# A change to a kernel

A Trainium2 kernel in raw Bass. Each change is traced through the code before it is run; then its result is given, and at the end why.

## The inputs

From the reference program:

~~~python
D_MODEL = 1024
BATCH = 1
SEQ = 256
DEPTH = 1
MLA_HEADS = 16
MLA_Q_RANK = 256
MLA_KV_RANK = 256
MLA_NOPE_DIM = 64
MLA_ROPE_DIM = 32
MLA_QK_DIM = MLA_NOPE_DIM + MLA_ROPE_DIM
MLA_V_DIM = D_MODEL // MLA_HEADS
ROPE_THETA = 10000.0
DIFF_HEADS = 8
DIFF_QK_DIM = 64
DIFF_V_DIM = D_MODEL // DIFF_HEADS
N_EXPERTS = 16
CAPACITY_FACTOR = 2
EXPERT_FF = 2 * D_MODEL
Q_BLOCK = 128
EPS = 1e-6
IN_COLS = (
    MLA_Q_RANK,
    MLA_KV_RANK,
    MLA_ROPE_DIM,
    DIFF_HEADS * 2 * DIFF_QK_DIM,
    DIFF_HEADS * 2 * DIFF_QK_DIM,
    DIFF_HEADS * DIFF_V_DIM,
    D_MODEL,
    D_MODEL,
)
IN_WIDTH = sum(IN_COLS)
HEAD_DIM = 64
CONV_HEADS = 4
ATTN_HEADS = 8
SGU_HEADS = 4
CONV_W = CONV_HEADS * HEAD_DIM
ATTN_W = ATTN_HEADS * HEAD_DIM
SGU_W = SGU_HEADS * HEAD_DIM
D_MIX = CONV_W + ATTN_W + SGU_W
D_IN_PROJ = 3 * CONV_W + 3 * ATTN_W + 2 * SGU_W
CONV_WIDTH = 3
CHUNK = 128
D_FF = 4 * D_MODEL
PLE_DIM = 256
_drawn_inputs = setup_inputs
def setup_inputs(seed=0):
    out = dict(first_inputs(seed))
    for name, value in second_inputs(seed + 1).items():
        if name != "x":
            out[name + "_2"] = value
    return out
def setup_inputs(seed=0):
    import zlib
    import numpy as np
    out = dict(_drawn_inputs(seed))
    spreads = {}
    factors = {'b_gate': 6.916,
     'mla_q_norm_w': 8.0,
     'mla_kv_norm_w': 8.0,
     'mla_q_hnorm_w': 8.0,
     'mla_k_hnorm_w': 8.0,
     'diff_q_hnorm_w': 3.999,
     'diff_k_hnorm_w': 4.744,
     'diff_lambda': 4.988,
     'diff_subln_w': 4.263,
     'ffn_norm_w': 3.595,
     'q_norm_g_2': 112.314,
     'k_norm_g_2': 200.0,
     'sgu_norm_g_2': 42.639,
     'sgu_b_2': 32.473,
     'norm3_g_2': 200.0,
     'norm2_g_2': 6.393,
     'p_2': 4.335,
     'w_ple_gate_2': 6.155,
     'w_ple_proj_2': 4.344}
    for name, (base, spread) in spreads.items():
        noise = np.random.default_rng([zlib.crc32(name.encode()), seed]).standard_normal(out[name].shape)
        drawn = base * np.exp(spread * noise) if base else spread * noise
        out[name] = __import__('jax').numpy.asarray(drawn.astype(out[name].dtype))
    for name, factor in factors.items():
        out[name] = (out[name] * factor).astype(out[name].dtype)
    return out
~~~

## The kernel

This version passes the check below. Parts that the changes do not touch are left out, as marked.

~~~python
from contextlib import ExitStack
import math
import concourse.bass as bass
import concourse.mybir as mybir
F32 = mybir.dt.float32
F32R = mybir.dt.float32r
I32 = mybir.dt.int32
ALU = mybir.AluOpType
ACT = mybir.ActivationFunctionType
AX = mybir.AxisListType.X
P = 128
T = 256
HALVES = T // P
D = 1024
KT = D // P
EPS = 1e-6
HEADS, QK, NOPE, ROPE, VD = 16, 96, 64, 32, 64
HR = ROPE // 2
RANK = 256
RT = RANK // P
C_COLS = 2 * RANK + ROPE
THETA = 10000.0
DHEADS, DQK, DV = 8, 64, 128
LAM_INIT = 0.8 - 0.6 * math.exp(-0.3 * 0)
EXPERTS, CAP, FF = 16, 32, 2048
FCOL = FF // 4
DCOL = D // 4
CONV, CONVW = 256, 3
SHEADS, SHD = 8, 64
SATT = SHEADS * SHD
SGU, SG = 256, 4
DFF = 4096
PLE = 256
SLOTS, SLOT = 16, 2048
OWN_SLOTS = 8
EXPERT_CHUNKS = 3 * KT
PAIR = 2
assert PAIR * EXPERT_CHUNKS % SLOTS == 0
DENSE_SLOTS = 5
WBUFS = OWN_SLOTS - DENSE_SLOTS
SBUF_BASE = 16512
VEC_ROWS = [("attn_norm_w", 8), ("mla_q_norm_w", 2), ("mla_kv_norm_w", 2), ("ffn_norm_w", 8), ("norm1_g_2", 8),
            ("norm2_g_2", 8), ("norm3_g_2", 8), ("conv_w_2", 6), ("sgu_b_2", 4), ("diff_q_hnorm_w", 1),
            ("diff_k_hnorm_w", 1)]
VEC = {}
for _name, _rows in VEC_ROWS:
    VEC[_name] = sum(r for _, r in VEC_ROWS[:len(VEC)])
NVEC = sum(r for _, r in VEC_ROWS)
ROW_VECS = [("mla_q_hnorm_w", QK), ("mla_k_hnorm_w", QK),
            ("diff_subln_w", DV), ("q_norm_g_2", SHD), ("k_norm_g_2", SHD), ("sgu_norm_g_2", SGU),
            ("diff_lambda", 4 * DQK)]
ROW = {}
for _name, _n in ROW_VECS:
    ROW[_name] = sum(n for _, n in ROW_VECS[:len(ROW)])
NROW = sum(n for _, n in ROW_VECS)
INV_FREQ = [1.0 / THETA ** (2 * i / ROPE) for i in range(HR)]
TWO_PI_PARTS = (6.28125, 0.0019350051879882812, 3.0199157663446332e-07)
ROUND = 1.5 * 2.0 ** 23
PI_BELOW = 3.1415925
RSQRT_MAGIC = float(0x5F3759DF)
def hybrid_blocks(nc, t):
    ctx = ExitStack()
    with ctx:
        used = [SBUF_BASE]
        def sb(name, shape, dt=F32):
            v = nc.alloc_sbuf_tensor_at(name, shape, dt, offset=used[0]).ap()
            used[0] += (math.prod(shape[1:]) * 4 + 31) // 32 * 32
            return v
        def sem(name):
            return ctx.enter_context(nc.semaphore(name))
# ... lines 71 to 93 left out
        ps = ctx.enter_context(nc.psum_tensor("ps", [P, 8, 512], F32))
        psf = ps[:, :, :].rearrange("p b n -> p (b n)")
        def at(off, *shape):
            n = math.prod(shape)
            v = arena[:, off:off + n]
            names = "abcd"[:len(shape)]
            if len(shape) > 1:
                v = v.rearrange(f"p ({' '.join(names)}) -> p {' '.join(names)}", **dict(zip(names, shape)))
            return v
        def split_at(name, off, *shape):
            return nc.alloc_sbuf_tensor_at(name, [P, *shape], F32R, offset=arena_at + off * 4).ap()
        K = 1024
        dq = at(0, HALVES, D)
# ... lines 107 to 111 left out
        ga = at(14 * K, HALVES, D)
        gb = at(16 * K, HALVES, D)
# ... lines 114 to 126 left out
        EXPERT_RING = 2 * K
# ... lines 128 to 156 left out
        SC = 384
# ... lines 158 to 167 left out
        sq = xn[:, :, :].rearrange("p h d -> p (h d)")
# ... lines 169 to 181 left out
        ss_o, rstd_o = stat[:, 272:288], stat[:, 288:304]
# ... lines 183 to 208 left out
        gate_in, gate_ready = sem("gate_in"), sem("gate_ready")
        hT_done, hT_evac, hS_done, hS_read = sem("hT_done"), sem("hT_evac"), sem("hS_done"), sem("hS_read")
        max_ready, exp_done, prob_ready = sem("max_ready"), sem("exp_done"), sem("prob_ready")
        hP_done, hP_evac, hO_done, hO_evac = sem("hP_done"), sem("hP_evac"), sem("hO_done"), sem("hO_evac")
        od_sums, od_root, od_ready, merged_ready = sem("od_sums"), sem("od_root"), sem("od_ready"), sem("merged_ready")
# ... lines 214 to 233 left out
        FIRST_BLOCK = [("c", "w_in", 0, C_COLS, D, "B"), ("dq", "w_in", C_COLS, D, D, "A"),
# ... lines 235 to 239 left out
        SECOND_BLOCK = [("qk2", "w_in_2", 768, 1024, D, "B"), ("v2", "w_in_2", 1792, 512, D, "A"),
# ... lines 241 to 253 left out
        def done(name):
            return TILE0[name] + TILES[name]
        def slot_buf(slot):
            return ring[:, slot, :] if slot < OWN_SLOTS else at(EXPERT_RING + (slot - OWN_SLOTS) * SLOT, SLOT)
        def slot_view(slot, cols):
            return slot_buf(slot)[:, 0:2 * cols].rearrange("p (k c) -> p k c", k=2)
        last_dense = [i % DENSE_SLOTS for i in range(n_first - DENSE_SLOTS, n_first)]
        EXPERT_SLOT = [8, 9, last_dense[0], 10, 11, 12, 13, 14, 15, *last_dense[1:], 5, 6, 7]
        assert sorted(EXPERT_SLOT) == list(range(SLOTS))
        def landed(i):
            return 16 * (i // DENSE_SLOTS + 1 + (0 if i < n_first else EXPERTS * EXPERT_CHUNKS // SLOTS))
        def expert_slot(j_e, k):
            return EXPERT_SLOT[(j_e * EXPERT_CHUNKS + k) % SLOTS]
        def expert_landed(j_e, k):
            slot = expert_slot(j_e, k)
            before = len(range(slot, n_first, DENSE_SLOTS)) if slot < DENSE_SLOTS else 0
            return 16 * (before + (j_e * EXPERT_CHUNKS + k) // SLOTS + 1)
        ALL_EXPERTS = SLOTS + EXPERTS * EXPERT_CHUNKS
        SET = {"A": 0, "B": 4}
        def pset(s, h, n=D):
            return psf[:, 512 * SET[s] + h * D:512 * SET[s] + h * D + n]
# ... lines 275 to 279 left out
            def load(i):
                slot = i % DENSE_SLOTS
                if i >= n_first and i - DENSE_SLOTS < n_first:
                    sp.wait_ge(chunk_used, ALL_EXPERTS - SLOTS + EXPERT_SLOT.index(slot) + 1)
                elif i >= DENSE_SLOTS:
                    sp.wait_ge(chunk_split, i - DENSE_SLOTS + 1)
                sp.dma_start(slot_view(slot, chunks[i].shape[2]), chunks[i]).then_inc(slot_loaded[slot], 16)
# ... lines 287 to 330 left out
        N_VEC = len(VEC_ROWS) + 2
        N_SMALL = len(ROW_VECS) + 5
        N_MASKS = 7
        STAGES = ["attn", "merge", "mix", "ff", "ple"]
        TRANSPOSED = ["attn", "merge", "ffn", "mix", "ff", "ple"]
        EVACS = ["c", "dq", "uq0", "uq1", "ukv0", "ukv1", "dk", "dv", "qk2"]
        def evacuated(name):
            return EVACS.index(name) + 1
        @block.gpsimd
        def _(pool):
            count = [0]
            def step(ins):
                count[0] += 1
                ins.then_inc(pool_step, 1)
                pool.wait_ge(pool_step, count[0])
            def mask(buf, fill_in, fill_out, op, pattern, mult):
                step(pool.memset(buf[:, :], fill_in))
                pool.affine_select(out=buf[:, :], in_=buf[:, :], compare_op=op, fill=fill_out, base=0,
                                   pattern=pattern, channel_multiplier=mult).then_inc(masks_ready, 1)
            def low_parts(name, k0=0, k1=None):
                cols = COLS[name]
                for kt in range(k0, TILES[name] if k1 is None else k1):
                    n = TILE0[name] + kt
                    w = slot_view(n // 2 % DENSE_SLOTS, cols)[:, n % 2, :]
                    buf = w_split[:, n % WBUFS, :, 0:cols]
                    pool.wait_ge(split_hi, n + 1)
                    ins = pool.tensor_tensor(buf[:, 1, :], w, buf[:, 0, :].bitcast(F32), ALU.subtract)
                    ins.then_inc(split_lo, 1)
                    if n % 2:
                        pool.wait_ge(split_lo, n + 1)
                        pool.sem_inc(chunk_split, 1)
# ... lines 362 to 376 left out
            step(pool.tensor_scalar(wl, wl, 1.0 - LAM_INIT, None, ALU.mult))
            pool.wait_ge(hO_evac, DHEADS)
            pool.wait_ge(sq_read, 5)
            for h in range(HALVES):
                pool.tensor_tensor(xn[:, h, :], dq[:, h, :], dq[:, h, :], ALU.mult).then_inc(od_sums, 1)
                low_parts("gate_b", 4 + h, 5 + h)
            pool.wait_ge(od_root, 1)
            for h in range(HALVES):
                od = dq[:, h, :].rearrange("p (n d) -> p n d", d=DV)
# ... lines 386 to 402 left out
        def _(act):
            def high_parts(name, k0=0, k1=None):
                cols = COLS[name]
                for kt in range(k0, TILES[name] if k1 is None else k1):
                    n = TILE0[name] + kt
                    i, slot = n // 2, n // 2 % DENSE_SLOTS
                    act.wait_ge(slot_loaded[slot], landed(i))
                    if n >= WBUFS:
                        act.wait_ge(tile_used, n - WBUFS + 1)
                    act.activation(w_split[:, n % WBUFS, 0, 0:cols], slot_view(slot, cols)[:, n % 2, :],
                                   ACT.Copy).then_inc(split_hi, 1)
            def square_half():
                act.activation(xn[:, 0, :], xs[:, 0, :], ACT.Square, accum_out=ss_x[:, 0:1]).then_inc(sq_act, 1)
            def scale_half(n):
                act.wait_ge(rstd_ready, n + 1)
                act.activation(xn[:, 0, :], xs[:, 0, :], ACT.Copy, scale=rstd_x[:, 0:1]).then_inc(xn_act, 1)
            def high_stage(s, base, weight):
                for kt in range(KT):
                    if kt % 2 == 0:
                        act.wait_ge(tr_done, 4 * TRANSPOSED.index(s) + kt // 2 + 1)
                    scale = vec[:, VEC[weight] + kt:VEC[weight] + kt + 1] if weight else 1.0
                    act.activation(hT_hi[:, kt, :], ps[:, base + kt // 2, (kt % 2) * T:(kt % 2 + 1) * T], ACT.Copy,
                                   scale=scale).then_inc(hi_ready, 1)
            def evac(name, *parts):
                act.wait_ge(tile_used, done(name))
                scale = rstd_0[:, 0:1] if name[0] in "cd" else rstd_x[:, 0:1] if name == "qk2" else 1.0
                src = pset(SETS[name], 0, COLS[name])
                for dst, cut in parts:
                    ins = act.activation(dst, cut(src), ACT.Copy, scale=scale)
                ins.then_inc(block_act, 1)
            def squares(n, src, dst):
                if n:
                    act.wait_ge(sq_read, n)
                act.activation(dst, src, ACT.Square).then_inc(sq_ready, 1)
            def whole(src):
                return src
# ... lines 439 to 443 left out
            high_parts("c", 3)
            high_parts("dq", 0, 3)
            act.wait_ge(rstd_ready, 1)
            evac("c", (c_sb[:, 0, :], whole))
            act.wait_ge(block_act, evacuated("c"))
            act.wait_ge(block_dve, evacuated("c"))
            for j in range(2):
                for h in range(HALVES):
                    act.activation(sq[:, (2 * j + h) * RANK:(2 * j + h + 1) * RANK], c_sb[:, h, j * RANK:(j + 1) * RANK], ACT.Square,
                                   accum_out=ss_c[:, 2 * j + h:2 * j + h + 1]).then_inc(c_sq, 1)
            for h in range(HALVES):
                act.activation(sq[:, D + h * ROPE:D + (h + 1) * ROPE], c_sb[:, h, 2 * RANK:C_COLS], ACT.Square,
                               accum_out=ss_kr[:, h:h + 1]).then_inc(c_sq, 1)
            high_parts("dq", 3)
            for j in range(2):
                act.wait_ge(cT_done, j + 1)
                for kt in range(RT):
                    w = VEC["mla_q_norm_w" if j == 0 else "mla_kv_norm_w"] + kt
                    act.activation(cT[0][:, j, kt, :], ps[:, 4 + j, kt * T:(kt + 1) * T], ACT.Copy,
                                   scale=vec[:, w:w + 1]).then_inc(cT_hi, 1)
            high_parts("uq0")
            high_parts("uq1", 0, 1)
            evac("dq", (dq[:, 0, :], whole))
            act.wait_ge(block_act, evacuated("dq"))
            act.wait_ge(block_dve, evacuated("dq"))
            act.wait_ge(c_norm, 4)
            squares(0, dq.rearrange("p h d -> p (h d)"), sq)
            high_parts("uq1", 1)
            act.wait_ge(lam_in, 1)
# ... lines 473 to 481 left out
            def kv_parts(h, i):
                heads = slice(i * HEADS // 2, (i + 1) * HEADS // 2)
                k_out = kf[:, h, :].rearrange("p (n d) -> p n d", d=QK)[:, heads, 0:NOPE]
                v_out = v1[:, h, :].rearrange("p (n d) -> p n d", d=VD)[:, heads, :]
                return ((k_out, lambda src: src.rearrange("p (n d) -> p n d", d=128)[:, :, 0:NOPE]),
                        (v_out, lambda src: src.rearrange("p (n d) -> p n d", d=128)[:, :, NOPE:128]))
# ... lines 488 to 491 left out
            act.wait_ge(block_dve, evacuated("ukv1"))
            squares(1, q[:, 0, :], sq[:, 0:HEADS * QK])
            high_parts("dk", 3, 5)
            squares(2, q[:, 1, :], sq[:, 0:HEADS * QK])
            high_parts("dk", 5, 7)
            squares(3, kf.rearrange("p h (n d) -> p (h n) d", d=QK)[:, :, 0:NOPE], sq.rearrange("p (n d) -> p n d", d=NOPE))
            high_parts("dk", 7)
            high_parts("dv", 0, 3)
            evac("dk", (dk[:, 0, :], whole))
            act.wait_ge(block_act, evacuated("dk"))
            act.wait_ge(block_dve, evacuated("dk"))
            squares(4, dk.rearrange("p h d -> p (h d)"), sq)
            high_parts("dv", 3)
            high_parts("gate_a", 0, 3)
            evac("dv", (dv[:, 0, :], whole))
            def diff_probs(u):
                act.wait_ge(hP_done, u + 1)
                if u >= 2:
                    act.wait_ge(hO_done, u - 1)
                act.activation(pt_sb[u % 2], ps[:, 7, :].rearrange("p (k t) -> p k t", k=2), ACT.Copy).then_inc(hP_evac, 1)
            def diff_output(u):
                act.wait_ge(hO_done, u + 1)
                act.activation(dq[:, :, u * DV:(u + 1) * DV], ps[:, 4, 0:T].rearrange("p (h d) -> p h d", h=2),
                               ACT.Copy).then_inc(hO_evac, 1)
            for i in range(DHEADS + 1):
                if i < DHEADS:
                    act.wait_ge(hT_done, i + 1)
                    if i >= 2:
                        act.wait_ge(hS_done, i - 1)
                    act.activation(qkT[i % 2][:, 0:T], ps[:, 4, 0:T], ACT.Copy, scale=qk_w)
                    act.activation(qkT[i % 2][:, T:2 * T], ps[:, 4, T:2 * T], ACT.Copy).then_inc(hT_evac, 1)
                if i + 3 < DHEADS:
                    high_parts("gate_a", i + 3, i + 4)
                if i == DHEADS:
                    high_parts("gate_b", 0, 2)
                if i >= 1:
                    u = i - 1
                    act.wait_ge(max_ready, u + 1)
                    for j in range(4):
                        e = act.activation(diff_scores[u % 3][:, j, :], diff_scores[u % 3][:, j, :], ACT.Exp,
                                           bias=mxn[u % 2][:, j:j + 1], accum_out=sums[u % 2][:, j:j + 1])
                    e.then_inc(exp_done, 1)
                if i >= 3:
                    diff_probs(i - 3)
                if i >= 4:
                    diff_output(i - 4)
            gate_b_at = {0: 2, 2: 3, 3: 4, 5: 5, 7: 6, 9: 7}
            for i in range(HEADS + 1):
                if i < HEADS:
                    u = DHEADS + i
                    act.wait_ge(hT_done, u + 1)
                    act.wait_ge(hS_done, u - 1)
                    act.activation(qkT[u % 2][0:QK, :], ps[0:QK, 4, :], ACT.Copy).then_inc(hT_evac, 1)
                if i in gate_b_at:
                    high_parts("gate_b", gate_b_at[i], gate_b_at[i] + 1)
                if i in (11, 13, 15):
                    high_parts("out", (i - 11) // 2, (i - 9) // 2)
                if i < 2:
                    diff_probs(DHEADS - 2 + i)
                if i >= 1:
                    u = DHEADS + i - 1
                    act.wait_ge(max_ready, u + 1)
                    act.wait_ge(hP_done, u - 1)
                    for h in range(HALVES):
                        e = act.activation(scores[u % 2][:, h, :], ps[:, 5, h * T:(h + 1) * T], ACT.Exp,
                                           bias=mxn[u % 2][:, h:h + 1], scale=QK ** -0.5, accum_out=sums[u % 2][:, h:h + 1])
                    e.then_inc(exp_done, 1)
                if i < 3:
                    diff_output(DHEADS - 3 + i)
                if i == 0:
                    act.wait_ge(gate_in, 2)
                    act.activation(ga, ga, ACT.Sigmoid).then_inc(gate_ready, 1)
                    act.dma_start(bgate, t["b_gate"][0, D:2 * D].partition_broadcast(P)).then_inc(gate_bias_loaded, 16)
            for h in range(HALVES):
                act.wait_ge(gate_in, 3 + h)
                act.activation(gb[:, h, :], gb[:, h, :], ACT.Sigmoid).then_inc(gate_ready, 1)
            high_stage("merge", 0, None)
            act.wait_ge(hP_done, DHEADS + HEADS)
            act.dma_start(sgu_in, t["sgu_w_2"][0].rearrange("g a b -> a g b")).then_inc(late_loaded, 16)
            act.dma_start(p_in, t["p_2"][0, 0].rearrange("(h p) d -> p h d", p=P)).then_inc(late_loaded, 16)
            high_parts("out", 3)
            act.wait_ge(x_ready, 1)
            square_half()
            for kt in (2, 3, 6, 7):
                act.wait_ge(tr_done, 4 * TRANSPOSED.index("ffn") + kt // 2 + 1)
                act.activation(hT_f[:, kt, :], ps[:, kt // 2, (kt % 2) * T:(kt % 2 + 1) * T], ACT.Copy,
                               scale=vec[:, VEC["ffn_norm_w"] + kt:VEC["ffn_norm_w"] + kt + 1]).then_inc(router_act, 1)
            scale_half(1)
            act.wait_ge(rmax_ready, 1)
            for h in range(HALVES):
                e = act.activation(logit[:, h, :], logit[:, h, :], ACT.Exp, bias=rmax[:, h:h + 1],
                                   accum_out=rsum[:, h:h + 1])
            e.then_inc(rexp_done, 1)
            act.wait_ge(logit_done, 1)
            act.wait_ge(xn_act, 1)
            act.wait_ge(xn_dve, 1)
            for h in range(HALVES):
                act.activation(xn_hi[:, h, :], xn[:, h, :], ACT.Copy).then_inc(xn_hi_ready, 1)
            act.wait_ge(pw_done, 2)
            act.activation(wsT, ps[:, 0, :].rearrange("p (g t) -> p g t", g=SG), ACT.Copy).then_inc(pw_raw, 1)
# ... lines 592 to 616 left out
            act.wait_ge(block_dve, evacuated("qk2"))
            act.activation(sq, qk2.rearrange("p h d -> p (h d)"), ACT.Square).then_inc(sq_ready, 1)
            high_parts("v2", 3)
            high_parts("conv", 0, 3)
# ... lines 621 to 623 left out
            def filling(p, first, n):
                for f in range(4 * p + 3 + first, 4 * p + 3 + first + n):
                    name = ("conv", "cuv", "out2")[f // KT]
                    high_parts(name, f % KT, f % KT + 1)
# ... lines 628 to 648 left out
            act.wait_ge(sq_read, 6)
            act.activation(sq[:, 0:HALVES * SGU], cv2.rearrange("p h d -> p (h d)"), ACT.Square).then_inc(sq_ready, 1)
            act.wait_ge(arg_ready, SHEADS // 2)
            act.activation(lb[1], lb[1], ACT.Exp).then_inc(w_exp, 1)
# ... lines 653 to 666 left out
            for b in range(4):
                act.wait_ge(tile_used, done(f"up{b}"))
                for j in range(4):
# ... lines 670 to 676 left out
                    act.activation(fT[0][:, 2 * k:2 * k + 2, :], f_r[k % 2].rearrange("p (c t) -> p c t", c=2),
                                   ACT.Square).then_inc(f_hi, 1)
                    following = f"up{b + 1}" if b < 3 else "down"
                    high_parts(following, 3 + j, 4 + j)
                if b < 3:
                    high_parts(following, 7)
                    high_parts(f"up{b + 2}" if b < 2 else "down", 0, 3)
            high_parts("down", 7)
            high_parts("gate2", 0, 3)
# ... lines 686 to 691 left out
            for h in range(HALVES):
                act.activation(gate2[:, h, :], pset(SETS["gate2"], h), ACT.Sigmoid, scale=rstd_x[:, h:h + 1]).then_inc(gate2_ready, 1)
        @block.vector
        def _(dve):
            count = [0]
            def step(ins):
                count[0] += 1
                ins.then_inc(dve_step, 1)
                dve.wait_ge(dve_step, count[0])
            def roots(ss, out, n, dim, ready=None):
                v, a, y = nw[0][:, 0:n], nw[1][:, 0:n], nw[2][:, 0:n]
                step(dve.tensor_scalar(v, ss, 1.0 / dim, EPS, ALU.mult, ALU.add))
                step(dve.tensor_scalar(a.bitcast(I32), v.bitcast(I32), 1, None, ALU.logical_shift_right))
                step(dve.tensor_scalar(y.bitcast(I32), a.bitcast(I32), -1.0, RSQRT_MAGIC, ALU.mult, ALU.add))
                step(dve.tensor_scalar(v, v, -0.5, None, ALU.mult))
                for k in range(3):
                    step(dve.tensor_tensor(a, y, y, ALU.mult))
                    step(dve.tensor_tensor(a, a, v, ALU.mult))
                    last = dve.scalar_tensor_tensor(out if k == 2 else y, a, 1.5, y, ALU.add, ALU.mult)
                    if k < 2 or ready is None:
                        step(last)
                last.then_inc(ready, 1) if ready is not None else None
            def square_half():
                step(dve.scalar_tensor_tensor(xn[:, 1, :], xs[:, 1, :], 1.0, xs[:, 1, :], ALU.mult, ALU.mult,
                                              accum_out=ss_x[:, 1:2]))
            def norm(n, scaled=True, squared=False):
                if not squared:
                    square_half()
                dve.wait_ge(sq_act, n + 1)
                roots(ss_x, rstd_x, 2, D, rstd_ready)
                dve.wait_ge(rstd_ready, n + 1)
                if scaled:
                    dve.tensor_scalar(xn[:, 1, :], xs[:, 1, :], rstd_x[:, 1:2], None, ALU.mult).then_inc(xn_dve, 1)
            def low_stage(s, base, weight):
                for kt in range(KT):
                    if kt % 2 == 0:
                        dve.wait_ge(hi_ready, KT * STAGES.index(s) + kt + 2)
                    src = ps[:, base + kt // 2, (kt % 2) * T:(kt % 2 + 1) * T]
                    scale = vec[:, VEC[weight] + kt:VEC[weight] + kt + 1] if weight else 1.0
                    dve.scalar_tensor_tensor(hT_lo[:, kt, :], src, scale, hT_hi[:, kt, :].bitcast(F32), ALU.mult,
                                             ALU.subtract).then_inc(lo_ready, 1)
            def evac(name, *parts):
                dve.wait_ge(tile_used, done(name))
                src = pset(SETS[name], 1, COLS[name])
                for dst, cut in parts:
                    if name[0] in "cd" or name == "qk2":
                        root = rstd_x if name == "qk2" else rstd_0
                        ins = dve.tensor_scalar(dst, cut(src), root[:, 1:2], None, ALU.mult)
                    else:
                        ins = dve.tensor_copy(dst, cut(src))
                ins.then_inc(block_dve, 1)
            def whole(src):
                return src
            def rows(name):
                n = dict(ROW_VECS)[name]
                return row[:, ROW[name]:ROW[name] + n]
# ... lines 748 to 791 left out
            step(dve.tensor_tensor(lam_t, lam_v[:, :, 0, :], lam_v[:, :, 1, :], ALU.mult))
            dve.tensor_reduce(lam_s, lam_t, AX, ALU.add).then_inc(lam_in, 1)
            step(dve.tensor_tensor(rows("mla_q_hnorm_w")[:, 0:NOPE], rows("mla_q_hnorm_w")[:, 0:NOPE],
                                   rows("mla_k_hnorm_w")[:, 0:NOPE], ALU.mult))
# ... lines 796 to 810 left out
            def head_sums(n, src, out):
                dve.wait_ge(sq_ready, n + 1)
                dve.tensor_reduce(out, src, AX, ALU.add).then_inc(sq_read, 1)
                dve.wait_ge(sq_read, n + 1)
            def diff_norm(n, buf):
                v = buf.rearrange("p h (n d) -> p (h n) d", d=DQK)
                head_sums(n, sq.rearrange("p (n d) -> p n d", d=DQK), ss_d)
                roots(ss_d, rstd_d, 2 * HEADS, DQK)
                dve.tensor_tensor(v, v, rstd_d.unsqueeze(2).to_broadcast([P, 2 * HEADS, DQK]), ALU.mult).then_inc(dqk_ready, 1)
            def rotate(x1, x2, cos, sin, t1, t2, third=None):
                if third in (None, 0):
                    step(dve.tensor_tensor(t1, x1, sin, ALU.mult))
                    step(dve.tensor_tensor(t2, x2, sin, ALU.mult))
                if third in (None, 1):
                    step(dve.tensor_tensor(x1, x1, cos, ALU.mult))
                    step(dve.tensor_tensor(x1, x1, t2, ALU.subtract))
                if third in (None, 2):
                    step(dve.tensor_tensor(x2, x2, cos, ALU.mult))
                    step(dve.tensor_tensor(x2, x2, t1, ALU.add))
            def rope(third):
                q4 = q.rearrange("p h (n d) -> p h n d", d=QK)
                full = [P, HALVES, HEADS, HR]
                rotate(q4[:, :, :, NOPE:NOPE + HR], q4[:, :, :, NOPE + HR:QK], cos_t.unsqueeze(2).to_broadcast(full),
                       sin_t.unsqueeze(2).to_broadcast(full), *rope_t, third=third)
            diff_norm(0, dq)
            dve.wait_ge(lam_exp, 1)
            step(dve.tensor_scalar(lam, lam_s[:, 0:1], LAM_INIT, lam_s[:, 1:2], ALU.add, ALU.subtract))
# ... lines 838 to 845 left out
            for h in range(HALVES):
                head_sums(1 + h, sq[:, 0:HEADS * QK].rearrange("p (n d) -> p n d", d=QK), ss_q[:, h * HEADS:(h + 1) * HEADS])
            head_sums(3, sq.rearrange("p (n d) -> p n d", d=NOPE), ss_k)
            step(dve.tensor_tensor(ss_k.rearrange("p (h n) -> p h n", h=HALVES), ss_k.rearrange("p (h n) -> p h n", h=HALVES),
                                   ss_kr.unsqueeze(2).to_broadcast([P, HALVES, HEADS]), ALU.add))
            roots(ss_h, rstd_h, 2 * n_heads, QK)
            evac("dk", (dk[:, 1, :], whole))
            diff_norm(4, dk)
# ... lines 854 to 857 left out
            def gate_bias(name, g, h):
                dve.wait_ge(tile_used, done(name))
                dve.scalar_tensor_tensor(g[:, h, :], pset(SETS[name], h), rstd_0[:, h:h + 1], bgate,
                                         ALU.mult, ALU.add).then_inc(gate_in, 1)
            for i in range(1, DHEADS + 2):
                if i - 1 < DHEADS:
# ... lines 864 to 872 left out
                    dve.wait_ge(hS_read, 2 * u + 2)
                    step(dve.tensor_reduce(mxn[u % 2], s, AX, ALU.max))
                    dve.tensor_scalar(mxn[u % 2], mxn[u % 2], -1.0, None, ALU.mult).then_inc(max_ready, 1)
                if i >= 2:
# ... lines 877 to 904 left out
                if i >= DHEADS:
                    gate_bias("gate_a", ga, i - DHEADS)
            for i in range(1, HEADS + 3):
                if i >= 3:
                    step(dve.reciprocal(rec[(DHEADS + i - 3) % 2][:, 0:2], sums[(DHEADS + i - 3) % 2][:, 0:2]))
                if i - 1 < HEADS:
                    u = DHEADS + i - 1
                    dve.wait_ge(hS_done, u + 1)
                    if i >= 1:
                        dve.wait_ge(exp_done, u - 1)
                    step(dve.tensor_reduce(mxn[u % 2][:, 0:2], ps[:, 5, :].rearrange("p (h k) -> p h k", h=2), AX, ALU.max))
                    dve.tensor_scalar(mxn[u % 2][:, 0:2], mxn[u % 2][:, 0:2], -QK ** -0.5, None, ALU.mult).then_inc(max_ready, 1)
                if 0 <= i - 2 < HEADS:
                    u = DHEADS + i - 2
                    dve.wait_ge(hP_done, u + 1)
                    dve.wait_ge(hO_done, u - 1)
                    dve.tensor_copy(pt_sb[u % 2], ps[:, 6, :].rearrange("p (k t) -> p k t", k=2)).then_inc(hP_evac, 1)
                if 0 <= i - 3 < HEADS:
                    hd = i - 3
                    u = DHEADS + hd
                    r = rec[u % 2]
                    if hd == 0:
                        dve.wait_ge(gate_ready, 1)
                    dve.wait_ge(hO_done, u + 1)
                    for h in range(HALVES):
                        g = ga[:, h, hd * VD:(hd + 1) * VD]
                        o = dve.scalar_tensor_tensor(g, ps[:, 7, h * VD:(h + 1) * VD], r[:, h:h + 1], g, ALU.mult, ALU.mult)
                    o.then_inc(hO_evac, 1)
                if i in (HEADS - 2, HEADS - 1):
                    dve.wait_ge(gate_bias_loaded, 16)
                    gate_bias("gate_b", gb, i - HEADS + 2)
                if i == HEADS + 2:
                    dve.wait_ge(od_ready, 1)
                    for h in range(HALVES):
                        dve.wait_ge(gate_ready, 2 + h)
                        step(dve.tensor_tensor(dq[:, h, :], dq[:, h, :], gb[:, h, :], ALU.mult))
                    dve.wait_ge(hO_evac, DHEADS + HEADS - 1)
                    c = slice(0, D - P)
                    dve.tensor_tensor(ga[:, :, c], ga[:, :, c], dq[:, :, c], ALU.add).then_inc(merged_ready, 1)
                if i == 6:
                    dve.wait_ge(od_sums, HALVES)
                    step(dve.tensor_reduce(ss_o, sq.rearrange("p (n d) -> p n d", d=DV), AX, ALU.add))
                    roots(ss_o, rstd_o, 2 * DHEADS, DV, od_root)
            dve.wait_ge(hO_evac, DHEADS + HEADS)
            c = slice(D - P, D)
            dve.tensor_tensor(ga[:, :, c], ga[:, :, c], dq[:, :, c], ALU.add).then_inc(merged_ready, 1)
            low_stage("merge", 0, None)
            def add_product(name):
                dve.wait_ge(tile_used, done(name))
                for h in range(HALVES):
                    dve.tensor_tensor(xs[:, h, :], pset(SETS[name], h), xs[:, h, :], ALU.add).then_inc(x_ready, 1)
            add_product("out")
            dve.wait_ge(x_ready, 2)
            square_half()
            for kt in (0, 1, 4, 5):
                dve.wait_ge(tr_done, 4 * TRANSPOSED.index("ffn") + kt // 2 + 1)
                dve.tensor_scalar(hT_f[:, kt, :], ps[:, kt // 2, (kt % 2) * T:(kt % 2 + 1) * T],
                                  vec[:, VEC["ffn_norm_w"] + kt:VEC["ffn_norm_w"] + kt + 1], None, ALU.mult).then_inc(router_dve, 1)
            norm(1, squared=True)
            work, sel, eq, cum, zero = (routing[:, i, :] for i in range(5))
            step(dve.memset(zero, 0.0))
            dve.wait_ge(logit_done, 1)
            lp = ps[:, 4, 0:HALVES * EXPERTS].rearrange("p (h e) -> p h e", h=HALVES)
            for h in range(HALVES):
                dve.tensor_scalar(logit[:, h, :], lp[:, h, :], rstd_x[:, h:h + 1], None, ALU.mult).then_inc(dve_step, 1)
                count[0] += 1
            dve.wait_ge(dve_step, count[0])
            step(dve.tensor_reduce(rmax, logit, AX, ALU.max))
            dve.tensor_scalar(rmax, rmax, -1.0, None, ALU.mult).then_inc(rmax_ready, 1)
            dve.wait_ge(rexp_done, 1)
# ... lines 975 to 1027 left out
            evac("qk2", (qk2[:, 1, :], whole))
            head_sums(5, sq.rearrange("p (n d) -> p n d", d=SHD), ss_d)
            roots(ss_d, rstd_d, 4 * SHEADS, SHD)
            v = qk2.rearrange("p h (n d) -> p (h n) d", d=SHD)
            step(dve.tensor_tensor(v, v, rstd_d.unsqueeze(2).to_broadcast([P, 4 * SHEADS, SHD]), ALU.mult))
# ... lines 1033 to 1041 left out
            def gating_norm():
                head_sums(6, sq[:, 0:HALVES * SGU].rearrange("p (n d) -> p n d", d=SGU // SG), ss_d[:, 0:2 * SG])
                roots(ss_d[:, 0:2 * SG], rstd_d[:, 0:2 * SG], 2 * SG, SGU // SG)
                v = cv2.rearrange("p h (n d) -> p (h n) d", d=SGU // SG)
                step(dve.tensor_tensor(v, v, rstd_d[:, 0:2 * SG].unsqueeze(2).to_broadcast([P, 2 * SG, SGU // SG]), ALU.mult))
                dve.tensor_tensor(cv2, cv2, rows("sgu_norm_g_2").unsqueeze(1).to_broadcast([P, HALVES, SGU]),
                                  ALU.mult).then_inc(cv_ready, 1)
            def gated_unit():
                dve.wait_ge(sv_done, 1)
                for g in range(SG):
                    w = SGU // SG
                    s = ps[:, 1, :].rearrange("p (h d) -> p h d", h=HALVES)[:, :, g * w:(g + 1) * w]
                    b = vec[:, VEC["sgu_b_2"] + g:VEC["sgu_b_2"] + g + 1]
                    dve.scalar_tensor_tensor(yc[:, :, g * w:(g + 1) * w], s, b, u2[:, :, g * w:(g + 1) * w], ALU.add,
                                             ALU.mult).then_inc(yc_ready, 1)
            def split_y(src, k, ready):
                step(dve.tensor_copy(yT[0][:, k:k + 1, :], src))
                dve.tensor_tensor(yT[1][:, k:k + 1, :], src, yT[0][:, k:k + 1, :].bitcast(F32), ALU.subtract).then_inc(ready, 1)
            def conv_inputs():
                r2 = root_row.unsqueeze(1).to_broadcast([P, 2, T])
                dve.wait_ge(tile_used, done("conv"))
                a_b, a_c, a_h = (ps[:, b, :].rearrange("p (c t) -> p c t", c=2) for b in range(3))
                step(dve.tensor_tensor(a_hT, a_h, r2, ALU.mult))
                step(dve.tensor_tensor(conv[:, :, CONVW - 1:], a_c, a_hT, ALU.mult))
                step(dve.tensor_tensor(a_bT, a_b, r2, ALU.mult))
                dve.sem_inc(conv_read, 1)
                step(dve.tensor_tensor(conv[:, :, CONVW - 1:], conv[:, :, CONVW - 1:], r2, ALU.mult))
            def convolution():
                for ct in range(2):
                    w = [vec[:, VEC["conv_w_2"] + 2 * j + ct:VEC["conv_w_2"] + 2 * j + ct + 1] for j in range(CONVW)]
                    step(dve.tensor_scalar(conv_y, conv[:, ct, 0:T], w[0], None, ALU.mult))
                    for j in range(1, CONVW):
                        step(dve.scalar_tensor_tensor(conv_y, conv[:, ct, j:j + T], w[j], conv_y, ALU.mult, ALU.add))
                    step(dve.tensor_tensor(conv_y, conv_y, a_bT[:, ct, :], ALU.mult))
                    split_y(conv_y.unsqueeze(1), ct, y_conv)
                    dve.wait_ge(y_conv, ct + 1)
            def diagonal(buf):
                return buf.rearrange("p m (c t) -> p m c t", t=P)[:, :, 0:3:2, :]
# ... lines 1080 to 1139 left out
        def _(pe):
            def mixed(kt):
                return (y_conv, kt + 1) if kt < 2 else (y_pair, kt - 1) if kt < 6 else (y_gate, 1)
            def transposes(s, src, base, ready=None):
                for h in range(HALVES):
                    if ready is not None:
                        ready(h)
                    for b in range(4):
                        for kt in (2 * b, 2 * b + 1):
                            m = pe.transpose(ps[:, base + b, (kt % 2) * T + h * P:(kt % 2) * T + (h + 1) * P],
                                             src[:, h, kt * P:(kt + 1) * P], ident[:, :])
                        if h == HALVES - 1:
                            m.then_inc(tr_done, 1)
            def stage_ready(s, kt=KT - 1):
                pe.wait_ge(lo_ready, KT * STAGES.index(s) + kt + 1)
# ... lines 1155 to 1187 left out
                    def pass_T(ct, part_w, left, start, stop):
                        return pe.matmul(ps[:, SET[SETS[name]] + ct // 2, (ct % 2) * T:(ct % 2 + 1) * T],
                                         w[:, part_w, ct * P:(ct + 1) * P], left[:, kt, :], start=start, stop=stop,
                                         skip_group_check=True)
# ... lines 1192 to 1200 left out
            def out_of_psum(name):
                pe.wait_ge(block_act, evacuated(name))
                pe.wait_ge(block_dve, evacuated(name))
# ... lines 1204 to 1210 left out
            tiles("dq", hT, range(0, 6))
            pe.wait_ge(c_norm, 4)
            out_of_psum("c")
            for j in range(2):
# ... lines 1215 to 1218 left out
                m.then_inc(cT_done, 1)
            tiles("dq", hT, range(6, KT))
            pe.wait_ge(cT_lo, 2 * RT)
            tiles("uq0", [c[:, 0] for c in cT])
            out_of_psum("dq")
            tiles("uq1", [c[:, 0] for c in cT])
            out_of_psum("uq0")
# ... lines 1226 to 1231 left out
            tiles("dv", hT)
            def diff_probs(u):
                pe.wait_ge(prob_ready, 2 * u + 2)
                if u >= 1:
                    pe.wait_ge(hP_evac, u)
                for kb in range(2):
                    for h in range(HALVES):
                        m = pe.transpose(ps[:, 7, kb * T + h * P:kb * T + (h + 1) * P],
                                         diff_scores[u % 3][:, h, kb * P:(kb + 1) * P], ident[:, :])
                m.then_inc(hP_done, 1)
            def diff_output(u, transposed):
                pe.wait_ge(hP_evac, u + 1)
                pe.wait_ge(hT_evac, transposed)
                if u >= 1:
                    pe.wait_ge(hO_evac, u)
                for h in range(HALVES):
                    for kb in range(2):
                        m = pe.matmul(ps[:, 4, h * P:(h + 1) * P], pt_sb[u % 2][:, kb, h * P:(h + 1) * P],
                                      dv[:, kb, u * DV:(u + 1) * DV], start=kb == 0, stop=kb == 1)
                m.then_inc(hO_done, 1)
            pe.wait_ge(dqk_ready, 2)
            out_of_psum("dk")
            for i in range(DHEADS + 1):
                if i >= 1:
# ... lines 1256 to 1259 left out
                    for h in range(HALVES):
                        for mp in range(2):
                            r = slice(DQK * mp, DQK * (mp + 1))
                            m = pe.matmul(ps[:, 5 + mp, h * T:(h + 1) * T], qkT[u % 2][r, h * P:(h + 1) * P],
                                          qkT[u % 2][r, T:2 * T], start=True, stop=True)
                    m.then_inc(hS_done, 1)
                if i < DHEADS:
                    if i >= 1:
                        pe.wait_ge(hT_evac, i)
                    if i >= 5:
                        pe.wait_ge(hO_evac, i - 4)
                    for j, buf in enumerate((dq, dk)):
                        for h in range(HALVES):
                            m = pe.transpose(ps[:, 4, j * T + h * P:j * T + (h + 1) * P], buf[:, h, i * P:(i + 1) * P], ident[:, :])
# ... lines 1274 to 1278 left out
                if i >= 3:
                    diff_probs(i - 3)
                if i >= 4:
                    diff_output(i - 4, min(i + 1, DHEADS))
            gate_b_halves = {1: (0, 1), 2: (2, 3), 3: (4, 5), **{i: (i + 2,) for i in range(4, 2 * KT - 2)}}
            pe.wait_ge(qk_ready, 3)
            for i in range(HEADS + 3):
                if i < HEADS:
                    u = DHEADS + i
                    pe.wait_ge(hT_evac, u)
                    if i <= 3:
                        pe.wait_ge(hO_evac, DHEADS - 3 + i)
                    for j, buf in enumerate((q, kf)):
                        for h in range(HALVES):
# ... lines 1293 to 1305 left out
                for k in gate_b_halves.get(i, ()):
                    pe.wait_ge(gate_in, 2)
                    tiles("gate_b", hT, [k // 2], [512 * (k % 2)])
                    if k == 2 * KT - 1:
                        pe.sem_inc(chunk_used, 1)
                if i < 2:
                    diff_probs(DHEADS - 2 + i)
                if 0 <= i - 2 < HEADS:
                    u = DHEADS + i - 2
                    pe.wait_ge(exp_done, u + 1)
                    pe.wait_ge(hP_evac, u)
                    for kb in range(2):
                        for h in range(HALVES):
                            m = pe.transpose(ps[:, 6, kb * T + h * P:kb * T + (h + 1) * P], scores[u % 2][:, h, kb * P:(kb + 1) * P], ident[:, :])
                    m.then_inc(hP_done, 1)
                if i < 3:
                    diff_output(DHEADS - 3 + i, DHEADS + i + 1)
                if 0 <= i - 3 < HEADS:
                    hd = i - 3
                    u = DHEADS + hd
                    pe.wait_ge(hP_evac, u + 1)
                    pe.wait_ge(hO_evac, u)
                    for h in range(HALVES):
                        for kb in range(2):
                            m = pe.matmul(ps[:, 7, h * VD:(h + 1) * VD], pt_sb[u % 2][:, kb, h * P:(h + 1) * P],
                                          v1[:, kb, hd * VD:(hd + 1) * VD], start=kb == 0, stop=kb == 1)
                    m.then_inc(hO_done, 1)
            pe.wait_ge(gate_in, 4)
            for kt in range(KT):
                pe.wait_ge(merged_ready, 1 if kt < KT - 1 else 2)
                for h in range(HALVES):
                    m = pe.transpose(ps[:, kt // 2, (kt % 2) * T + h * P:(kt % 2) * T + (h + 1) * P],
                                     ga[:, h, kt * P:(kt + 1) * P], ident[:, :])
                if kt % 2:
                    m.then_inc(tr_done, 1)
            pe.wait_ge(hO_done, DHEADS + HEADS)
            pe.sem_inc(chunk_used, 4)
            pe.wait_ge(tr_done, 4 * TRANSPOSED.index("merge") + 4)
            pe.sem_inc(chunk_used, 2)
            pe.wait_ge(hO_evac, DHEADS + HEADS)
            for c in range(KT // 2):
                tiles("out", hT, [2 * c, 2 * c + 1], ready=lambda kt: stage_ready("merge", kt))
                pe.sem_inc(chunk_used, 1)
            pe.wait_ge(tile_used, done("out"))
            pe.sem_inc(chunk_used, WBUFS)
            transposes("ffn", xs, 0, ready=lambda h: pe.wait_ge(x_ready, 1 + h))
            pe.wait_ge(router_act, KT // 2)
            pe.wait_ge(router_dve, KT // 2)
            for h in range(HALVES):
                for kt in range(KT):
                    m = pe.matmul(ps[:, 4, h * EXPERTS:(h + 1) * EXPERTS], hT_f[:, kt, h * P:(h + 1) * P], router[:, kt, :],
                                  start=kt == 0, stop=kt == KT - 1)
            m.then_inc(logit_done, 1)
            pe.wait_ge(late_loaded, 32)
# ... lines 1360 to 1381 left out
                    def chunk_wait(k):
                            pe.wait_ge(slot_loaded[expert_slot(j_e, k)],
                                       16 * (PAIR * EXPERT_CHUNKS // SLOTS) * pair_i + expert_landed(j_e, k))
# ... lines 1385 to 1445 left out
            for p in range(SHEADS // 2 + 1):
                if p < SHEADS // 2:
                    if p >= 1:
                        pe.wait_ge(lr_ready, p)
                    for m in range(2):
                        r = slice(SHD * m, SHD * (m + 1))
                        pe.matmul(ps[:, 4 + m, 0:T], qkT2[r, p, T:T + P], qkT2[r, p, 0:T], start=True, stop=True)
                        last = pe.matmul(ps[:, 4 + m, T:SC], qkT2[r, p, T + P:2 * T], qkT2[r, p, P:T], start=True, stop=True)
# ... lines 1454 to 1514 left out
INPUTS = ["x", "positions", "attn_norm_w", "w_in", "b_gate", "mla_q_norm_w", "mla_w_uq", "mla_kv_norm_w", "mla_w_ukv",
# ... lines 1516 to 1519 left out
def kernel(**inputs):
# ... lines 1521 to 1525 left out
    for name in INPUTS:
        a = np.ascontiguousarray(inputs[name])
        arrays[f"in_{name}"] = a
        t[name] = nc.dram_tensor(f"in_{name}", a.shape, mybir.dt.from_np(a.dtype), kind="ExternalInput").ap()
    t["out"] = nc.dram_tensor("out_x", (1, T, D), F32, kind="ExternalOutput").ap()
# ... lines 1531 to 1534 left out
~~~

## The check

Each version is built for the chip and then run in the instruction-level simulator with its race detector on. The run must end, and the outputs must be finite and agree with the reference within bounds. A version can fail by a data race, a semaphore race, a deadlock, NaN or inf, wrong values, a read of memory that it has not written, or a refusal by the build. The simulator fills memory that was never written with NaN and refuses most reads of bytes that still belong to an earlier tile.

## Change 1, to the kernel above

~~~diff
--- before.py
+++ after.py
@@ -524,6 +524,9 @@
                     high_parts("gate_a", i + 3, i + 4)
                 if i == DHEADS:
                     high_parts("gate_b", 0, 2)
+                if i == DHEADS:
+                    diff_probs(i - 3)
+                    diff_output(i - 4)
                 if i >= 1:
                     u = i - 1
                     act.wait_ge(max_ready, u + 1)
@@ -531,9 +534,9 @@
                         e = act.activation(diff_scores[u % 3][:, j, :], diff_scores[u % 3][:, j, :], ACT.Exp,
                                            bias=mxn[u % 2][:, j:j + 1], accum_out=sums[u % 2][:, j:j + 1])
                     e.then_inc(exp_done, 1)
-                if i >= 3:
+                if 3 <= i < DHEADS:
                     diff_probs(i - 3)
-                if i >= 4:
+                if 4 <= i < DHEADS:
                     diff_output(i - 4)
             gate_b_at = {0: 2, 2: 3, 3: 4, 5: 5, 7: 6, 9: 7}
             for i in range(HEADS + 1):
@@ -562,9 +565,10 @@
                     act.wait_ge(gate_in, 2)
                     act.activation(ga, ga, ACT.Sigmoid).then_inc(gate_ready, 1)
                     act.dma_start(bgate, t["b_gate"][0, D:2 * D].partition_broadcast(P)).then_inc(gate_bias_loaded, 16)
-            for h in range(HALVES):
-                act.wait_ge(gate_in, 3 + h)
-                act.activation(gb[:, h, :], gb[:, h, :], ACT.Sigmoid).then_inc(gate_ready, 1)
+            act.wait_ge(gate_in, 4)
+            for c in range(2):
+                g = gb[:, :, c * 512:(c + 1) * 512]
+                act.activation(g, g, ACT.Sigmoid).then_inc(gate_ready, 1)
             high_stage("merge", 0, None)
             act.wait_ge(hP_done, DHEADS + HEADS)
             act.dma_start(sgu_in, t["sgu_w_2"][0].rearrange("g a b -> a g b")).then_inc(late_loaded, 16)
@@ -933,21 +937,18 @@
                 if i in (HEADS - 2, HEADS - 1):
                     dve.wait_ge(gate_bias_loaded, 16)
                     gate_bias("gate_b", gb, i - HEADS + 2)
-                if i == HEADS + 2:
-                    dve.wait_ge(od_ready, 1)
-                    for h in range(HALVES):
-                        dve.wait_ge(gate_ready, 2 + h)
-                        step(dve.tensor_tensor(dq[:, h, :], dq[:, h, :], gb[:, h, :], ALU.mult))
-                    dve.wait_ge(hO_evac, DHEADS + HEADS - 1)
-                    c = slice(0, D - P)
-                    dve.tensor_tensor(ga[:, :, c], ga[:, :, c], dq[:, :, c], ALU.add).then_inc(merged_ready, 1)
                 if i == 6:
                     dve.wait_ge(od_sums, HALVES)
                     step(dve.tensor_reduce(ss_o, sq.rearrange("p (n d) -> p n d", d=DV), AX, ALU.add))
+                if i == 7:
                     roots(ss_o, rstd_o, 2 * DHEADS, DV, od_root)
+            dve.wait_ge(od_ready, 1)
             dve.wait_ge(hO_evac, DHEADS + HEADS)
-            c = slice(D - P, D)
-            dve.tensor_tensor(ga[:, :, c], ga[:, :, c], dq[:, :, c], ALU.add).then_inc(merged_ready, 1)
+            for i in range(2):
+                c = slice(i * 512, (i + 1) * 512)
+                dve.wait_ge(gate_ready, 2 + i)
+                step(dve.tensor_tensor(dq[:, :, c], dq[:, :, c], gb[:, :, c], ALU.mult))
+                dve.tensor_tensor(ga[:, :, c], ga[:, :, c], dq[:, :, c], ALU.add).then_inc(merged_ready, 1)
             low_stage("merge", 0, None)
             def add_product(name):
                 dve.wait_ge(tile_used, done(name))
@@ -1332,7 +1333,7 @@
                     m.then_inc(hO_done, 1)
             pe.wait_ge(gate_in, 4)
             for kt in range(KT):
-                pe.wait_ge(merged_ready, 1 if kt < KT - 1 else 2)
+                pe.wait_ge(merged_ready, 1 if kt < KT // 2 else 2)
                 for h in range(HALVES):
                     m = pe.transpose(ps[:, kt // 2, (kt % 2) * T + h * P:(kt % 2) * T + (h + 1) * P],
                                      ga[:, h, kt * P:(kt + 1) * P], ident[:, :])
~~~

### Trace

1. The diff, hunk by hunk.
 - ACT, first attention loop: at `i == DHEADS` (8), `diff_probs(5)` and `diff_output(4)` move ahead of the exponential of unit 7. It touches banks 7 and 4, `pt_sb[1]`, `dq`, `hP_evac` and `hO_evac`.
 - ACT, old slots: the later calls are limited to `i < DHEADS`.
 - ACT, after the second loop: the sigmoid of `gb` is cut by 512 columns instead of by half, after `gate_in` 4. `gate_ready` still reaches 3.
 - DVE: the `i == HEADS + 2` block goes, `roots(ss_o, ...)` moves from i=6 to i=7, and the merge becomes two 512-column parts over `dq`, `gb`, `ga`, `merged_ready`.
 - PE: merge transposes wait `merged_ready` 1 for kt 0..3 and 2 for kt 4..7.

2. Call counts in the first ACT loop. `diff_probs` runs at i=3..7 for u=0..4 and at i=8 for u=5; `diff_output` runs at i=4..7 for u=0..3 and at i=8 for u=4. The second loop adds probs 6, 7 and outputs 5, 6, 7. That gives 8 of each, in the same order.

3. Can ACT at i=8 block forever in front of `exp_done` 8? `diff_probs(5)` waits `hP_done` 6 and `hO_done` 4. PE at i=8 runs the scores of u=7 (needs `hT_evac` 8, given at ACT i=7), then `diff_probs(5)`, with `prob_ready` 12 and `hP_evac` 5. `hP_evac` 5 came from ACT i=7. `prob_ready` 12 belongs to unit 5, whose exponential ended at ACT i=6 (`exp_done` 6); the DVE stage `if i >= 2` reaches it at i=7, before the maximum of unit 7. The body of that stage is left out; its index follows the printed `i - 2` structure. PE `diff_output(4, 8)` needs `hP_evac` 5, `hT_evac` 8, `hO_evac` 4, all given by ACT i=7. Nothing there needs `exp_done` 8.

4. PE at i=8 may also run a `gate_a` tile in left-out lines. ACT's split of `gate_a` ended at i=4 (`i + 3` = 7), so such a tile needs nothing from behind the move. `high_parts("gate_b", 0, 2)` stays ahead of both versions' waits.

5. Did another engine use `hP_evac` 6 or `hO_evac` 5 as proof that exp 7 had ended? Exp 7 touches `diff_scores[1]`, `mxn[1]` and `sums[1]`. Rewriting `mxn[1]` for u=9 waits `exp_done` 8 (`u - 1`). PE reads `diff_scores[1]` for u=7 behind `prob_ready` 16, which comes after DVE has taken exp 7's result. PE's second loop at i=0 waits `hO_evac` 5 and writes bank 4, which exp 7 does not read; it works in SBUF. `sums[1]` of unit 5 is used by DVE at i=7, ahead of `max_ready` 8, for which exp 7 waits. The reordering exposes no access in the printed lines.

6. Is `pt_sb[1]` free for probs 5? Its last reader is the matmul of u=3, and `act.wait_ge(hO_done, u - 1)` is 4, which covers it. `diff_output(4)` writes `dq` columns 512:640; the transposes of those columns were completed for `hT_done` 5. Closed.

7. `roots` at i=7. `ss_o` is `stat[:, 272:288]`, filled under `step` at i=6. It has its own columns beside `rstd_o` at 288:304; iteration 7 names `rec`, `sums`, `mxn`, whose definitions are left out. `sq` is read only at i=6, so what `od_root` releases is behind that read. `nw` has no other writer in iteration 7.

8. Can the later `od_root` stall a tile that iteration 7 needs? Pool makes the low parts of `gate_b` tiles 4 and 5 before `pool.wait_ge(od_root, 1)`. PE uses k=8 at i=6, k=9 at i=7 (both tile 4), k=10 and 11 at i=8 and 9 (tile 5), and k=12 at i=10 (tile 6). DVE at i=7 waits `hS_done` 15, `hP_done` 14 and `hO_done` 13. The last two are printed PE work of i=7; the scores of u=14 are in left-out lines, on the same one-iteration offset. PE reaches these with tile 4 alone, so `od_root` arrives before tile 6 is asked for. No cycle.

9. ACT in the same stretch: tile 6 at i=7 needs `tile_used` through tile 3, used at PE i=5; tile 7 at i=9 needs tile 4, used at PE i=7; `out` tile 0 at i=11 needs tile 5, used at PE i=9. None passes through `od_root`.

10. The removed DVE block held waits for `od_ready` 1, `gate_ready` 2 and 3, and `hO_evac` 23. New code has `od_ready` 1, `hO_evac` 24, then `gate_ready` 2+i. Sigmoid part 0 covers columns 0:512 of both halves and gives `gate_ready` 2; part 1 gives 3. Multiply part 0 therefore reads finished columns on both halves. `gate_in` 3 and 4 come from DVE i=14 and 15, before DVE waits on ACT, so there is no circular wait. Operand shape is [128, 2, 512] in fp32 SBUF on both engines, legal for both.

11. Same-engine hazards on DVE: the Trainium skill's Vector engine page says the drain does not make a read after write safe. The `dq` product is under `step`, so the add sees it. The last writes of `ga` at hd=15 are covered by `hO_evac` 24. Part 1 of the add writes columns 512:1024, disjoint from part 0, which has no step.

12. PE: kt 0..3 read `ga` columns 0:512, the bytes of add part 0, behind `merged_ready` 1; kt 4..7 read 512:1024 behind 2. While PE reads 0:512, DVE writes other columns only. Banks 0..3 held `gate_b`; `pe.wait_ge(gate_in, 4)` remains. ACT's `high_stage` reads a bank after its `tr_done`, and PE is then on another bank.

13. Are expert slots released too early over `ga` or `gb`? `EXPERT_RING` is 2K, so slot 14 starts at 14K (`ga`) and slot 15 at 16K (`gb`). Both are released by the `chunk_used` increment of 2 after `tr_done` of "merge". The last transpose needs `merged_ready` 2, which follows DVE's last read of `gb`, `dq` and `ga` columns, and `gate_ready` 3, which follows ACT's last write of `gb`. Slots 10..13 are released after the transposes have been issued behind `merged_ready` 2 and after `hO_done` 24, with DVE's attention work finished. Covered.

14. Semaphore totals: `gate_ready` 3, `merged_ready` 2, `od_root` 1, and `hP_evac` and `hO_evac` unchanged. Each waiting value on `gate_ready`, `merged_ready` and `od_root` is met by one engine's ordered increments.

15. Arithmetic is unchanged apart from grouping. The riskiest new access is PE's early read of `ga` 0:512 beside DVE's second part; `merged_ready, 1 if kt < KT // 2 else 2` closes it. The remaining doubt lies in left-out lines of the attention loops and the placement of `stat` buffers. The forecast is a pass.

Verdict before the run: it passes the check (chance of passing: 91 in 100).

### Result

The version passed the check.

## Why change 1 passed

A near version deadlocked:

~~~text
DeadlockException: Deadlock detected!
simulate(): machine quiescent with 10 timeline(s) still parked — deadlock:
  The program has branches, so an instruction said to be still to come may never run.
  Core 0: PL is stuck at I-764 (TensorTensor, kernel.py:387): od_root (Sem169) is 0 and must be >= 1. Nothing found on this core adds to it.
  Core 0: DVE is stuck at I-2805 (EventSemaphore, just before kernel.py:925): hP_done (Sem164) is 16 and must be >= 17. PE I-4779 (Matmult, kernel.py:1315) would add 1, but comes 6 instructions after I-4772, where PE is stuck; 7 more instructions would add to it.
[cut]
~~~

From that version to this one:

~~~diff
--- before.py
+++ after.py
@@ -938,4 +938,9 @@
                     dve.wait_ge(gate_bias_loaded, 16)
                     gate_bias("gate_b", gb, i - HEADS + 2)
+                if i == 6:
+                    dve.wait_ge(od_sums, HALVES)
+                    step(dve.tensor_reduce(ss_o, sq.rearrange("p (n d) -> p n d", d=DV), AX, ALU.add))
+                if i == 7:
+                    roots(ss_o, rstd_o, 2 * DHEADS, DV, od_root)
             dve.wait_ge(od_ready, 1)
             dve.wait_ge(hO_evac, DHEADS + HEADS)
~~~

The place most likely to break is the chain DVE → Pool → PE. The change takes the `if i == HEADS + 2` block out of the DVE loop and moves `roots(ss_o, rstd_o, 2 * DHEADS, DV, od_root)` from i=6 to i=7. That call is the only printed source of `od_root`. Pool does `pool.wait_ge(od_root, 1)` right after the low parts of `gate_b` tiles 4 and 5, and so before that of tile 6. PE first needs tile 6 at i=10 (k=12), ahead of that iteration's `hP_done` increment. An increment from DVE at i=7 arrives in time, because DVE's highest waits on PE there are `hS_done` 15, `hP_done` 14 and `hO_done` 13, and its wait on ACT is `exp_done` 13; none of them needs tile 6.

The near version lacks both the `ss_o` reduction and `roots`. Its message says that `od_root` is 0 and "Nothing found on this core adds to it", with Pool stuck. DVE waits for `hP_done` 17, which is u=16, i=10. PE is parked 6 instructions before the increment, likely on tile 6's low part; the message does not name PE's wait. The hunk restores both lines.

The rule, from code and message, is that a wait needs an increment that can be reached without passing the waiter. The merge's regrouping is held by `gate_ready, 2 + i` and `merged_ready, 1 if kt < KT // 2 else 2`; no run shows it without them.

On a chip. No chip run of this version is shown, and a pass in the simulator leaves that open.

The trace in hindsight. Step 8 decided it: its tile count (tile 4 at i=6 and 7, tile 5 at i=8 and 9, tile 6 at i=10) matches the near run's stop at `hP_done` 17.

Step 10 is false in "before DVE waits on ACT": at i=14 DVE already waits for `exp_done` 20. What holds is that `gate_in` 3 and 4 precede its wait for `gate_ready` 2, and none of its waits at i=14 or 15 needs the sigmoid of `gb`.

Step 9 stops at `out` tile 0. Tiles 1 and 2 do depend on `od_root`, through `gate_b` tiles 6 and 7.

Steps 3, 4, 7 and 8 rested partly on left-out lines; the pass settles them for the simulator only.

To carry over. When a block that increments a semaphore is moved or removed inside an unrolled engine loop, find the increment that remains and the first iteration whose work sits behind its waiter, and check that the increment is reached first.
